# Three-layer adaLN network: attention, Hyena convolution and hybrid-attention mixers with FFNs

A Trainium2 kernel in Tile, and a series of changes to it. Each change is traced through the code, then its result is given.

The kernel keeps the residual `self.x` feature-major in SBUF and multiplies on TensorE with operands split into a high and a low `F32R` part, three matmuls per product in `mm3`. While `hyena_filter` computes eight blocks of filter spectra and stores them to `kspec` in DRAM, the callback `between` uses the gaps to build the first columns of `mod[0]`, load `self.x`, form the gain `n1_0`, run `first_norm` and hand the attention projections to `self.fill`. Those projections are Python generators that `pump` advances a few steps at a time. Tiles of one tag rotate through a fixed number of slots. Every wait is generated by Tile, for reads and writes of the same bytes from the order in which they are traced.

## The inputs

The reference program's inputs, by name, type and shape:

~~~text
x: float32 [1, 512, 1024]
c: float32 [1, 1024]
ada_w: float32 [2, 1024, 6144]
ada_b: float32 [2, 6144]
norm1_g: float32 [2, 1024]
norm2_g: float32 [2, 1024]
final_g: float32 [1024]
attn_w_qkv: float32 [1, 1024, 1536]
attn_w_o: float32 [1, 1024, 1024]
attn_q_gain: float32 [1, 64]
attn_k_gain: float32 [1, 64]
hy_w_in: float32 [1, 1024, 3072]
hy_conv_w: float32 [1, 3, 3072]
hy_conv_b: float32 [1, 3072]
hy_f_w1: float32 [1, 33, 64]
hy_f_b1: float32 [1, 64]
hy_f_w2: float32 [1, 64, 64]
hy_f_b2: float32 [1, 64]
hy_f_w3: float32 [1, 64, 4096]
hy_f_freq: float32 [1, 64]
hy_skip: float32 [1, 2, 1024]
hy_w_out: float32 [1, 1024, 1024]
s5_A_re: float32 [0, 2, 64, 64]
s5_A_im: float32 [0, 2, 64, 64]
s5_log_dt: float32 [0, 2, 64]
s5_B_re: float32 [0, 2, 64, 64, 16]
s5_B_im: float32 [0, 2, 64, 64, 16]
s5_C_re: float32 [0, 2, 64, 16, 64]
s5_C_im: float32 [0, 2, 64, 16, 64]
s5_D: float32 [0, 1024]
s5_w_glu: float32 [0, 1024, 2048]
ffn_w_up: float32 [2, 1024, 5632]
ffn_conv_w: float32 [2, 3, 2816]
ffn_conv_b: float32 [2, 2816]
ffn_w_down: float32 [2, 2816, 1024]
c_2: float32 [1, 1024]
w_ada_2: float32 [1024, 6144]
b_ada_2: float32 [6144]
g_attn_2: float32 [1024]
w_in_2: float32 [1024, 2312]
b_f_2: float32 [8]
sinks_2: float32 [8]
w_out_2: float32 [1024, 1024]
g_mlp_2: float32 [1024]
w_up_2: float32 [1024, 5632]
conv_w_2: float32 [3, 5632]
conv_b_2: float32 [5632]
w_down_2: float32 [2816, 1024]
g_final_2: float32 [1024]
~~~

## The kernel

This version passes the check below. Parts that the changes do not touch are left out, as marked.

~~~python
import itertools
import math
from contextlib import ExitStack
import numpy as np
import concourse.bass as bass
import concourse.tile as tile
from concourse import mybir
F32 = mybir.dt.float32
F32R = mybir.dt.float32r
AF = mybir.ActivationFunctionType
ALU = mybir.AluOpType
AX = mybir.AxisListType.X
P = 128
D = 1024
L = 512
KC = D // P
NF = 22
EPS = 1e-6
NEG = -1e30
HYE = [(0, 0), (1, 0), (0, 1), (1, 1), (2, 0), (0, 2), (1, 2), (2, 1), (0, 3), (1, 3), (2, 2), (2, 3)]
HYB = ["ka", "qa0", "qa1", "v0", "qa2", "v1", "qa3", "kb0", "qb0", "kb1", "qb1", "kb2", "qb2", "kb3", "qb3"]
PSUM = bass.MemoryType.PSUM
HALVES = ((0, 256), (256, 512))
STEPS = (4, 4)
ADA, LAST, NORM, FILL = {-1: (0, 4), 0: (8, 12)}, 0, 0, 1
ROPE = 16
TAGS = [("sc", 2), ("pt", 3), ("sc", 2), ("pt", 3), ("pt", 3)]
VEC = [
    ("ada_b0", 48), ("ada_b1", 48), ("ada_b2", 48),
    ("n1g0", 8), ("n1g1", 8), ("n2g0", 8), ("n2g1", 8), ("fg", 8),
    ("hcw", 72), ("hcb", 24), ("skip", 16),
# ... lines 32 to 35 left out
VOFF = {}
# ... lines 37 to 40 left out
NVEC = _o
class Build:
    def __init__(self, ctx, tc, a):
        self.ctx, self.tc, self.nc, self.a = ctx, tc, tc.nc, a
        self.bg = []
        self.later = []
        self.per_tick = 1
        self.fill = []
        self.made = {}
        self.late = iter(())
        self.wait = 0
        self.begun = None
        self.nt = 3
    def v(self, name, i=0, n=1):
        o, _ = VOFF[name]
        return self.vec[:, o + i : o + i + n]
    def tick(self):
        for _ in range(min(self.per_tick, len(self.bg))):
            self.bg.pop(0)()
    def pump(self, n):
        while n > 0 and self.fill:
            if next(self.fill[0], None) is None:
                self.fill.pop(0)
            else:
                n -= 1
    def need(self, key):
        while key not in self.made:
            self.pump(1)
        return self.made.pop(key)
    def flush(self):
        while self.bg:
            self.bg.pop(0)()
    def split(self, raw, hi, lo, eng=None):
        self.nc.scalar.activation(hi, raw, AF.Copy)
        return (eng or self.nc.vector).tensor_tensor(lo, raw, hi, op=ALU.subtract)
    def raw(self):
        return self.wp.tile([P, 1024], F32, tag="raw", name="raw", bufs=4)
    def stream(self, ap, n):
        parts = {}
        def part(p):
            if p not in parts:
# ... lines 82 to 84 left out
                hi = self.wp.tile([P, 1024], F32R, tag="whi", name="whi", bufs=3)
                lo = self.wp.tile([P, 1024], F32R, tag="wlo", name="wlo", bufs=3)
                last = self.split(raw, hi[:, :w], lo[:, :w])
                parts[p] = (hi, lo)
                with self.tc.issue_after(last.ins):
                    self.tick()
            return parts[p]
        def get(i, m=1):
            hi, lo = part(i // 8)
            o = (i % 8) * P
            return hi[:, o : o + m * P], lo[:, o : o + m * P]
        return get
    def mm3(self, out, lhs, rhs, start, stop):
        mm = self.nc.tensor.matmul
        mm(out, lhs[0], rhs[0], start=start, stop=False)
        mm(out, lhs[0], rhs[1], start=False, stop=False)
        return mm(out, lhs[1], rhs[0], start=False, stop=stop)
    def lin_ps(self, name="lin"):
        return self.psl.tile([P, 512], F32, tag="lin", name=name)
    def psx(self, tag, bufs, dt=F32):
        return self.ps.tile([P, 512], dt, tag=tag, name=tag, bufs=bufs)
    def setup(self):
        nc, tc, ctx = self.nc, self.tc, self.ctx
        self.pp = ctx.enter_context(tc.tile_pool(name="pp", bufs=1))
        self.wp = ctx.enter_context(tc.tile_pool(name="wp", bufs=2))
        self.psl = ctx.enter_context(tc.tile_pool(name="psl", bufs=2, space=PSUM))
        pp = self.pp
        self.vec = pp.tile([P, NVEC], F32, name="vec")
        nc.sync.dma_start(out=self.vec, in_=self.a["vec"])
        self.ident = pp.tile([P, P], F32, name="ident")
        nc.sync.dma_start(out=self.ident, in_=self.a["ident"])
        self.identR = pp.tile([P, P], F32R, name="identR")
        nc.vector.tensor_copy(self.identR, self.ident)
        self.mean1 = pp.tile([P, 1], F32, name="mean1")
        self.ones = pp.tile([P, P], F32, name="ones")
        nc.vector.memset(self.ones, 1.0)
        nc.vector.memset(self.mean1, 1.0 / D)
        self.one = pp.tile([P, 1], F32, name="one")
        nc.vector.memset(self.one, 1.0)
        self.half = pp.tile([P, 16], F32, name="half")
        nc.vector.memset(self.half, -0.5)
        self.x = pp.tile([P, KC, L], F32, name="x")
        self.hh = pp.tile([P, KC, L], F32R, name="hh")
        self.hl = pp.tile([P, KC, L], F32R, name="hl")
        self.mod = [pp.tile([P, 48], F32, name=f"mod{i}") for i in range(3)]
        self.rn = pp.tile([P, 16], F32, name="rn")
        self.G = {}
    def silu_c(self, pool, nm):
        self.cb = pool.tile([P, D], F32, name="cb" + nm)
        self.nc.sync.dma_start(out=self.cb, in_=self.a[nm])
        self.nc.scalar.activation(self.cb, self.cb, AF.Silu)
    def ada_col(self, layer, m, r):
        nc = self.nc
        mod = self.mod[layer]
        nc.vector.scalar_tensor_tensor(
            out=r, in0=r, scalar=1.0, in1=self.cb, op0=ALU.mult, op1=ALU.mult, accum_out=mod[:, m : m + 1]
        )
        if m % 8 == 7:
            nc.vector.tensor_tensor(
                mod[:, m - 7 : m + 1], mod[:, m - 7 : m + 1], self.v(f"ada_b{layer}", m - 7, 8), op=ALU.add
            )
    def ada_tasks(self, layer, js, pool, eng=None, n=1, tags=None):
        ms = [8 * j + i for j in js for i in range(8)]
        raw = {}
        def step(i):
            if i >= n:
                self.ada_col(layer, ms[i - n], raw.pop(i - n))
            if i < len(ms):
                tag = tags[i % n] if tags else "araw"
                raw[i] = pool.tile([P, D], F32, tag=tag, name="ada_raw", bufs=tags.count(tag) if tags else n)
                (eng or self.nc.sync).dma_start(out=raw[i], in_=self.a["ada_w"][layer, ms[i]])
        return [lambda i=i: step(i) for i in range(len(ms) + n)]
    def ada_first(self, ms, cT):
        nc = self.nc
        ps = self.lin_ps("ada")
        for i, m in enumerate(ms):
            r = self.raw()
            nc.sync.dma_start(out=r, in_=self.a["ada_f"][m])
            for k in range(KC):
                nc.tensor.matmul(
                    ps[:, i : i + 1], r[:, k * P : (k + 1) * P], cT[:, k : k + 1], start=k == 0, stop=k == KC - 1
                )
        o, n = ms[0], len(ms)
        nc.vector.tensor_tensor(self.mod[0][:, o : o + n], ps[:, :n], self.v("ada_b0", o, n), op=ALU.add)
    def ada_next(self, m):
        r = self.raw()
        self.nc.sync.dma_start(out=r, in_=self.a["ada_w"][0, m])
        self.ada_col(0, m, r)
    def m(self, layer, j, kc):
        return self.mod[layer][:, j * 8 + kc : j * 8 + kc + 1]
    def gain(self, name, layer, j, gname, times=None):
        nc = self.nc
        t = self.pp.tile([P, 8], F32, name="G" + name)
        nc.vector.scalar_tensor_tensor(
            out=t, in0=self.mod[layer][:, j * 8 : j * 8 + 8], scalar=1.0, in1=self.v(gname, 0, 8),
            op0=ALU.add, op1=ALU.mult,
        )
        if times:
            nc.vector.tensor_tensor(t, t, self.v(times, 0, 8), op=ALU.mult)
        return t
    def sq_add(self, pool, m, t0, t1, ss, scale=None, key="ss"):
        nc = self.nc
        xa = self.x[:, m, t0:t1]
        sc = 1.0 if scale is None else scale
        if m == 0:
            nc.scalar.activation(ss[:, t0:t1], xa, AF.Square, scale=sc)
            return
        sq = pool.tile([P, 512], F32, tag="tmp", name="sq", bufs=self.nt)
        nc.scalar.activation(sq[:, : t1 - t0], xa, AF.Square, scale=sc)
        eng = nc.vector if m >= 6 else nc.gpsimd
        eng.tensor_tensor(ss[:, t0:t1], ss[:, t0:t1], sq[:, : t1 - t0], op=ALU.add)
    def rstd(self, ss, t0, second=None):
        nc = self.nc
        if t0 == 0:
            self.R = self.pp.tile([P, L], F32, tag="R", name="R", bufs=1)
        ps = self.lin_ps("ms")
        n = 2 if second is None else 4
        for i in range(n):
# ... lines 203 to 205 left out
        r = self.pp.tile([P, 4], F32, tag="r", name="r", bufs=2)
        nc.vector.tensor_scalar(r[:, 0:2], ps[:, 0:2], scalar1=EPS, scalar2=None, op0=ALU.add)
        nc.gpsimd.tensor_tensor(r[:, 0:2], r[:, 0:2], self.half[:, 0:2], op=ALU.pow)
        Rt = self.R[:, t0 : t0 + 256]
        outs = [(0, Rt)]
        if second is not None:
            nc.vector.tensor_tensor(r[:, 2:4], ps[:, 2:4], r[:, 0:2], op=ALU.mult)
            nc.vector.tensor_tensor(r[:, 2:4], r[:, 2:4], r[:, 0:2], op=ALU.mult)
            nc.vector.tensor_scalar(r[:, 2:4], r[:, 2:4], scalar1=EPS, scalar2=None, op0=ALU.add)
            nc.gpsimd.tensor_tensor(r[:, 2:4], r[:, 2:4], self.half[:, 0:2], op=ALU.pow)
            nc.vector.tensor_tensor(r[:, 2:4], r[:, 2:4], r[:, 0:2], op=ALU.mult)
            outs = [(2, Rt), (0, second[1])]
        def spread():
            pss = [self.spread(r[:, c : c + 2], out) for c, out in outs]
            return pss[0] if t0 == 0 else Rt
        return spread
    def first_norm(self, pool):
        nc = self.nc
        ps = self.lin_ps("ms")
        for kc in range(KC):
            sq = pool.tile([P, 512], F32, tag="tmp", name="sq", bufs=self.nt)
# ... lines 227 to 231 left out
        r = self.pp.tile([P, 4], F32, tag="r", name="r", bufs=2)
        nc.vector.tensor_scalar(r, ps[:, :4], scalar1=EPS, scalar2=None, op0=ALU.add)
        nc.gpsimd.tensor_tensor(r, r, self.half[:, :4], op=ALU.pow)
        self.R = self.pp.tile([P, L], F32, tag="R", name="R", bufs=1)
# ... lines 236 to 238 left out
    def spread(self, r, out):
        nc = self.nc
        dg = self.pp.tile([P, 256], F32, tag="dg", name="dg", bufs=1)
        for i in range(2):
            nc.vector.tensor_scalar(
                dg[:, i * P : (i + 1) * P], self.ident, scalar1=r[:, i : i + 1], scalar2=None, op0=ALU.mult
            )
        ps = self.lin_ps("rb")
        nc.tensor.matmul(ps[:, :256], self.ones, dg, start=True, stop=True)
        nc.scalar.activation(out, ps[:, :256], AF.Copy)
        return ps[:, :256]
    def make_h(self, r, t0, t1, G, sh):
        nc = self.nc
        for kc in range(KC):
            t = self.pp.tile([P, 256], F32, tag="ht", name="ht", bufs=3)
# ... lines 254 to 266 left out
    def h_rhs(self, kc, t0=0, t1=L):
        return self.hh[:, kc, t0:t1], self.hl[:, kc, t0:t1]
    def m_tile(self, get, b0, nk, rhs, ps, t0, t1, k0=0):
        for k in range(k0, nk):
            ins = self.mm3(ps, get(b0 + k), rhs(k, t0, t1), k == 0, k == nk - 1)
            if t1 - t0 < L:
                self.beside(ins)
# ... lines 274 to 296 left out
    def begin_out(self, ap, n):
        get = self.stream(ap, KC * KC)
        self.begun = get, []
        for m in range(2):
            ps = self.lin_ps()
            self.begun[1].append((ps, n))
            for k in range(n):
                self.mm3(ps, get(m * KC + k), self.h_rhs(k), k == 0, False)
                yield 1
    def beside(self, ins):
        self.wait -= 1
        if self.wait == 0:
            with self.tc.issue_after(ins.ins):
                self.wait = next(self.late, 0)
    def begin_norm(self, steps):
        self.late = steps
        self.wait = next(steps)
    def end_norm(self):
        for _ in self.late:
            pass
    def resid(self, m, ps, t0, t1, gcol):
        self.nc.vector.scalar_tensor_tensor(
            out=self.x[:, m, t0:t1], in0=ps[:, : t1 - t0], scalar=gcol(m), in1=self.x[:, m, t0:t1],
            op0=ALU.mult, op1=ALU.add,
        )
    def ffn(self, layer, after, half, pools):
# ... lines 323 to 326 left out
        ghi = hp.tile([P, NF, L], F32R, name="ghi")
        glo = hp.tile([P, NF, L], F32R, name="glo")
# ... lines 329 to 344 left out
        def full(tile_i, ps):
# ... lines 346 to 349 left out
            t = pool.tile([P, L], F32, tag="tmp", name="ft", bufs=self.nt)
            if causal:
                va = pool.tile([P, L], F32, tag="tmp", name="fva", bufs=self.nt)
# ... lines 353 to 362 left out
        with tc.tile_pool(name="psf", bufs=6, space=PSUM) as self.ps:
            pss = {}
            def tile(n, t0, t1):
                if n not in pss:
                    pss[n] = self.psx("ff", 6)
                self.m_tile(get, n * KC, KC, self.h_rhs, pss[n][:, t0:t1], t0, t1)
# ... lines 369 to 380 left out
    def dft_mat(self, name, pool):
        n = self.a[name].shape[1]
        hi = pool.tile([P, n // 256, 256], F32R, name=name + "h")
        lo = pool.tile([P, n // 256, 256], F32R, name=name + "l")
        for i in range(n // 1024):
            raw = self.raw()
            self.nc.sync.dma_start(out=raw, in_=self.a[name][:, 1024 * i : 1024 * (i + 1)])
            sl = slice(4 * i, 4 * i + 4)
            self.split(raw.rearrange("p (a b) -> p a b", b=256), hi[:, sl], lo[:, sl])
        return hi, lo
    def sines(self, pool, ps, b, out):
        nc = self.nc
        arg = pool.tile([P, L], F32, tag="tmp", name="arg", bufs=self.nt)[:, :256]
        n = pool.tile([P, L], F32, tag="tmp", name="argn", bufs=self.nt)[:, :256]
# ... lines 395 to 406 left out
    def hyena_filter(self, between):
        nc, tc, a = self.nc, self.tc, self.a
        with ExitStack() as c:
            pool = c.enter_context(tc.tile_pool(name="filt", bufs=1))
            self.ps = c.enter_context(tc.tile_pool(name="psfi", bufs=1, space=PSUM))
            zT = pool.tile([P, L], F32, tag="tmp", name="zT", bufs=self.nt)[:66, :256]
            nc.sync.dma_start(out=zT, in_=a["zT"])
            w1 = pool.tile([66, P], F32, name="w1")
            nc.sync.dma_start(out=w1, in_=a["f_w1"])
            w2 = pool.tile([P, P], F32, name="w2")
            nc.sync.dma_start(out=w2, in_=a["f_w2"])
            dec, raw3 = {}, {}
            def load(blk):
                cg = blk // 2
                if cg not in dec:
                    dec[cg] = pool.tile([P, 4, 256], F32, tag="dec", name="dec", bufs=1)
                    nc.sync.dma_start(out=dec[cg], in_=a["decay"][cg])
                raw3[blk] = pool.tile([P, 512], F32, tag="w3r", name="w3r", bufs=1)
                nc.sync.dma_start(out=raw3[blk], in_=a["w3"][blk])
            load(0)
            C = self.dft_mat("dftC", pool)
            ps = self.psx("fp", 2)[:, :256]
            nc.tensor.matmul(ps, w1, zT, start=True, stop=True)
            a1 = pool.tile([P, L], F32, tag="tmp", name="a1", bufs=self.nt)[:, :256]
# ... lines 431 to 433 left out
            a2 = pool.tile([P, L], F32, tag="tmp", name="a2", bufs=self.nt)[:, :256]
            self.sines(pool, ps, self.v("fb2"), a2)
            st = pool.tile([P, L], F32R, name="st")
# ... lines 437 to 441 left out
            for cg in range(4):
                for o in range(2):
# ... lines 444 to 447 left out
                    wsd = pool.tile([P, 512], F32, tag="w3s", name="w3s", bufs=1)
                    nc.gpsimd.tensor_tensor(wsd[:, :256], raw[:, :256], raw[:, 256:], op=ALU.add)
                    nc.gpsimd.tensor_tensor(wsd[:, 256:], raw[:, :256], raw[:, 256:], op=ALU.subtract)
                    wh = pool.tile([P, 512], F32R, tag="w3h", name="w3h", bufs=1)
                    wl = pool.tile([P, 512], F32R, tag="w3l", name="w3l", bufs=1)
                    self.split(wsd, wh, wl)
                    eh = [pool.tile([P, 2, 256], F32R, tag="eh", name="eh", bufs=5) for _ in range(4)]
                    el = [pool.tile([P, 2, 256], F32R, tag="el", name="el", bufs=5) for _ in range(4)]
                    acc = pool.tile([P, 4, 256], F32, tag="kacc", name="kacc", bufs=1)
                    for tt in range(4):
                        q, jh = divmod(tt, 2)
                        ps = self.psx("fp", 2)
                        lt = st.rearrange("p (h j q) -> p q h j", h=2, q=2)[:, q, jh, :]
                        nc.tensor.matmul(ps, lt, wh, start=True, stop=False)
                        nc.tensor.matmul(ps, lt, wl, start=False, stop=True)
                        eo = pool.tile([P, 2, 256], F32, tag="eo", name="eo", bufs=2)
                        nc.vector.tensor_tensor(
# ... lines 465 to 467 left out
                        if tt == 0:
                            r0 = pool.tile([1, 256], F32, tag="row0", name="row0", bufs=1)
                            nc.vector.tensor_tensor(r0, eo[0:1, 0], eo[0:1, 1], op=ALU.add)
                            nc.scalar.activation(
                                eo[0:1], r0.unsqueeze(1).broadcast_to([1, 2, 256]), AF.Copy, scale=0.5
                            )
                        ab = pool.tile([P, 2, 256], F32, tag="ab", name="ab", bufs=1)
                        nc.scalar.activation(ab, eo, AF.Abs)
                        nc.vector.tensor_tensor(acc[:, tt], ab[:, 0], ab[:, 1], op=ALU.max)
                        nc.scalar.activation(eh[tt], eo, AF.Copy)
                        nc.gpsimd.tensor_tensor(el[tt], eo, eh[tt], op=ALU.subtract)
                        self.pump(STEPS[0])
                    ps = self.psx("fr", 1)
                    for ct in range(2):
                        for tt in range(4):
# ... lines 483 to 485 left out
                            )
                    r = self.rn[:, blk * 2 : blk * 2 + 2]
                    nc.vector.tensor_scalar(r, ps[:, 0:2], scalar1=512.0, scalar2=None, op0=ALU.mult)
                    nc.vector.reciprocal(r, r)
                    for ft in range(2):
                        self.pump(STEPS[1])
                        banks = self.spectrum(C, ft, lambda q, jh, part: (
                            eh[q * 2 + jh][:, part], el[q * 2 + jh][:, part]))
                        for q in range(2):
                            ks = pool.tile([P, 512], F32, tag="ks", name="ks", bufs=3)
                            nc.scalar.activation(ks, banks[q], AF.Copy)
                            nc.sync.dma_start(out=self.kspec[blk, ft, :, q * 512 : (q + 1) * 512], in_=ks)
                    between(blk, pool)
    def spectrum(self, C, ft, src):
        Ch, Cl = C
        banks = []
        for q in range(2):
            ps = self.psx("spec", 3)
            for part in range(2):
                for jh in range(2):
                    i = (q * 2 + jh) * 2 + part
                    self.mm3(
                        ps[:, part * 256 : (part + 1) * 256],
                        (Ch[:, i, ft * P : (ft + 1) * P], Cl[:, i, ft * P : (ft + 1) * P]),
                        src(q, jh, part), jh == 0, jh == 1,
                    )
            banks.append(ps)
        return banks
    def token_major(self, get, b0, evac):
        for tt in range(4):
            ps = self.lin_ps()
            for kc in range(KC):
                ins = self.mm3(
# ... lines 519 to 524 left out
    def att_psum(self, c):
        self.ps = c.enter_context(self.tc.tile_pool(name="psatt", bufs=1, space=PSUM))
    def pt_tiles(self, pool):
        return tuple(
            pool.tile([P, 4, 256], F32R, tag="PT" + x, name="PT" + x, bufs=2) for x in "hl"
        )
    def norm_probs(self, pr, sm, n):
        self.nc.gpsimd.tensor_tensor(pr, pr, sm.broadcast_to([P, n]), op=ALU.mult)
    def pv_out(self, ps, head, dst):
        nc = self.nc
        t = self.pp.tile([P, L], F32, tag="R", name="ot", bufs=1)[:64]
        nc.scalar.activation(t, ps[64:], AF.Copy)
        r = 64 * (head % 2)
        self.last = nc.vector.tensor_tensor(dst[r : r + 64, head // 2], ps[:64], t, op=ALU.add)
    def begin_attention(self, c):
        nc, a = self.nc, self.a
        pool = c.enter_context(self.tc.tile_pool(name="att0", bufs=1))
        V2 = pool.tile([P, 4, 4, 128], F32R, name="V2")
        of = pool.tile([P, KC, L], F32, name="of")
        AB = {nm: pool.tile([P, 2, 4, 64], F32, name="AB" + nm) for nm in "kq"}
        self.att = V2, of, AB
        get = self.stream(a["wqkv"], 6 * 16)
        def place(slot):
            return of[:, 2 * slot : 2 * slot + 2].rearrange("p a (b h d) -> p (a b) h d", h=4, d=64)
        def rows(nm, b0, slot, to=None):
            qs = place(slot)
            def evac(tt, ps):
                nc.scalar.activation(qs[:, tt].rearrange("p h d -> p (h d)"), ps[:, :256], AF.Copy)
            yield from self.token_major(get, b0, evac)
            if to is not None:
                self.roped(self.rope_pool, qs, AB[nm[0]], place(to))
                qs = place(to)
            self.made[nm] = qs
        def evac_v(tt, ps):
            pv = ps[:, :256].rearrange("p (h d) -> p h d", h=4)
            nc.scalar.activation(V2[:, tt, :, :64], pv, AF.Copy)
            nc.vector.tensor_tensor(V2[:, tt, :, 64:], pv, V2[:, tt, :, :64], op=ALU.subtract)
        self.q3 = rows("q3", 80, 3)
        return [
            rows("k", 0, 1, 0), rows("q0", 16, 2, 1), self.token_major(get, 32, evac_v), rows("q1", 48, 3, 2),
            rows("q2", 64, 3),
        ]
    def rope_tables(self, pool):
        nc, a = self.nc, self.a
        tb = pool.tile([P, 512], F32, tag="tmp", name="rope", bufs=self.nt)
        cosd, sind = (tb[:, o : o + 128].rearrange("p (t d) -> p t d", t=4) for o in (0, 128))
        nc.sync.dma_start(out=cosd, in_=a["cosd"])
        nc.sync.dma_start(out=sind, in_=a["sind"])
        for nm, g in (("k", tb[:, 256:320]), ("q", tb[:, 320:384])):
            nc.sync.dma_start(out=g, in_=a[nm + "gain"])
            if nm == "q":
                nc.vector.tensor_scalar(g, g, scalar1=0.125, scalar2=None, op0=ALU.mult)
            A, B = self.att[2][nm][:, 0], self.att[2][nm][:, 1]
            def gb(lo):
                return g[:, lo : lo + 32].unsqueeze(1).broadcast_to([P, 4, 32])
            nc.vector.tensor_tensor(A[:, :, :32], cosd, gb(0), op=ALU.mult)
            nc.vector.tensor_tensor(A[:, :, 32:], cosd, gb(32), op=ALU.mult)
            nc.vector.tensor_tensor(B[:, :, 32:], sind, gb(0), op=ALU.mult)
            nc.vector.scalar_tensor_tensor(
                out=B[:, :, :32], in0=sind, scalar=-1.0, in1=gb(32), op0=ALU.mult, op1=ALU.mult
            )
    def roped(self, pool, qs, AB, t1):
# ... lines 587 to 589 left out
        ss = pool.tile([P, 16], F32, tag="qss", name="qss", bufs=2)
        y = pool.tile([P, 16], F32, tag="qy", name="qy", bufs=2)
# ... lines 592 to 595 left out
        A, B = AB[:, 0], AB[:, 1]
        def bc(t, lo, hi):
            return t[:, :, lo:hi].unsqueeze(2).broadcast_to([P, 4, 4, hi - lo])
        nc.vector.tensor_tensor(t1, qs, bc(A, 0, 64), op=ALU.mult)
        for lo in (0, 32):
            t2 = pool.tile([P, L], F32, tag="tmp", name="qt2", bufs=self.nt)
# ... lines 602 to 605 left out
    def attention(self, after, half):
        nc, tc, a = self.nc, self.tc, self.a
        with ExitStack() as c:
            pool = c.enter_context(tc.tile_pool(name="attn", bufs=1))
            self.att_psum(c)
            KH = pool.tile([P, 4, L], F32R, name="KH")
            KL = pool.tile([P, 4, L], F32R, name="KL")
            V2, of, AB = self.att
            def heads_first(src, h):
                pt = self.psx("pt", 3, F32R)
                for tt in range(4):
                    nc.tensor.transpose(
                        pt[:, tt * P : (tt + 1) * P], src[:, tt, h].rearrange("p a d -> p (a d)"), self.identR
                    )
                return pt
            def halves(t1):
                q2 = pool.tile([P, 4, 4, 2, 64], F32R, tag="q2", name="q2", bufs=1)
                nc.scalar.activation(q2[:, :, :, 0], t1, AF.Copy)
                nc.vector.tensor_tensor(q2[:, :, :, 1], t1, q2[:, :, :, 0], op=ALU.subtract)
                return q2
            def queries_T(q2, h):
                t = pool.tile([P, L], F32R, tag="qT", name="qT", bufs=4)
                nc.scalar.activation(t, heads_first(q2, h), AF.Copy)
                return t
# ... lines 630 to 640 left out
            def prepare(kv):
                for i in range(16):
                    j = i if kv < 2 else i - 8
                    if j == 0:
                        q = self.need(f"q{kv + 1}")
                        if kv > 0:
                            t1 = pool.tile([P, 4, 4, 64], F32, tag="qt1", name="qt1", bufs=1)
# ... lines 648 to 657 left out
            def to_rhs(kc, eng=None):
                self.split(of[:, kc], self.hh[:, kc], self.hl[:, kc], eng)
            def last():
                for kc in range(6):
                    to_rhs(kc, nc.gpsimd)
                yield
                yield from self.begin_out(a["wo"], 6)
# ... lines 665 to 676 left out
    def head(self, pool, h, qT, KH, KL, V, of):
        nc = self.nc
        pv = self.psx("pv", 1)
        for b in range(2):
            PTh, PTl = self.pt_tiles(pool)
            for i in range(2):
# ... lines 683 to 687 left out
                nm = pool.tile([P, 1], F32, tag="nm", name="nm", bufs=4)
                sm = pool.tile([P, 1], F32, tag="sm", name="sm", bufs=4)
                nc.vector.tensor_reduce(out=nm, in_=sc, op=ALU.max, axis=AX, negate=True)
                pr = pool.tile([P, L], F32, tag="tmp", name="pr", bufs=self.nt)
# ... lines 692 to 707 left out
    def hyena(self, after, half):
        nc, tc, a = self.nc, self.tc, self.a
        with ExitStack() as c:
            pool = c.enter_context(tc.tile_pool(name="hy", bufs=1))
            self.ps = c.enter_context(tc.tile_pool(name="pshy", bufs=1, space=PSUM))
            zf = pool.tile([P, KC, L], F32, name="zf")
# ... lines 714 to 720 left out
            def tile(i):
                if i < 3:
                    return first[i]
                ps = self.lin_ps()
                self.m_tile(get, i * KC, KC, self.h_rhs, ps, 0, L)
                return ps
            def branch(part, cg):
                if part == 0:
                    dst = zf[:, 2 * cg : 2 * cg + 2]
                else:
                    dst = pool.tile([P, 2, L], F32, tag="xg", name="xg", bufs=3)
# ... lines 732 to 748 left out
            C = self.dft_mat("dftC", pool)
# ... lines 750 to 769 left out
    def long_conv(self, pool, C, Ge, z, cg, o, gate):
        nc = self.nc
        blk = cg * 2 + o
        zTh = pool.tile([P, 4, 256], F32R, tag="zTh", name="zTh", bufs=1)
        zTl = pool.tile([P, 4, 256], F32R, tag="zTl", name="zTl", bufs=1)
# ... lines 775 to 784 left out
        for ft in range(2):
            K = pool.tile([P, 2, 2, 256], F32, tag="K", name="K", bufs=2)
            nc.sync.dma_start(out=K.rearrange("p a b c -> p (a b c)"), in_=self.kspec[blk, ft])
            KS = pool.tile([P, 2, 256], F32, tag="KS", name="KS", bufs=1)
            nc.gpsimd.tensor_tensor(KS, K[:, 0], K[:, 1], op=ALU.add)
            nc.gpsimd.tensor_tensor(K[:, 1], K[:, 0], K[:, 1], op=ALU.subtract)
            KSD = [KS, K[:, 1]]
            def t512(nm):
                return pool.tile([P, 2, 256], F32, tag="cv", name=nm, bufs=8)
            banks = self.spectrum(C, ft, lambda q, jh, part: (zTh[:, q * 2 + jh], zTl[:, q * 2 + jh]))
            ev = pool.tile([P, 512], F32, tag="tmp", name="ev", bufs=self.nt)
# ... lines 796 to 807 left out
            PMh = pool.tile([P, 2, 512], F32R, tag="PMh", name="PMh", bufs=2)
            PMl = pool.tile([P, 2, 512], F32R, tag="PMl", name="PMl", bufs=2)
# ... lines 810 to 834 left out
    def hybrid(self, after, half):
        nc, tc, a = self.nc, self.tc, self.a
        with ExitStack() as c:
            pool = c.enter_context(tc.tile_pool(name="hyb", bufs=1))
            self.att_psum(c)
            bfs = pool.tile([P, 16], F32, name="bfs")
            nc.sync.dma_start(out=bfs, in_=a["bfs"])
            V2 = pool.tile([P, 4, 10, 128], F32R, name="V2")
            of = pool.tile([P, KC, L], F32, name="of")
            ls = pool.tile([P, 4, 8], F32, name="ls")
            get = self.stream(a["whyb"], 48 + 13 * KC)
            def ev(h0, n, c0):
                def evac(tt, ps):
                    pv = ps[:, c0 : c0 + n * 64].rearrange("p (h d) -> p h d", h=n)
                    nc.scalar.activation(V2[:, tt, h0 : h0 + n, :64], pv, AF.Copy)
                    nc.vector.tensor_tensor(
                        V2[:, tt, h0 : h0 + n, 64:], pv, V2[:, tt, h0 : h0 + n, :64], op=ALU.subtract
                    )
                return evac
            def ev_last(tt, ps):
                ev(8, 2, 120)(tt, ps)
                nc.vector.tensor_tensor(ls[:, tt], ps[:, 248:256], bfs[:, :8], op=ALU.add)
# ... lines 857 to 867 left out
            sT = pool.tile([P, 384], F32R, name="sT")
            fT = pool.tile([P, 384], F32R, name="fT")
            nc.vector.tensor_copy(sT, cst[:, :384])
            nc.vector.tensor_copy(fT, cst[:, 384:768])
            sel = pool.tile([40, 8], F32, name="sel")
            nc.vector.tensor_tensor(sel, self.ident[:40, 0:8], self.ident[:40, 32:40], op=ALU.add)
            t = pool.tile([P, 4, 8], F32, name="lst")
# ... lines 875 to 878 left out
            Fq = pool.tile([P, 4, 8], F32, name="Fq")
# ... lines 880 to 888 left out
            FK = pool.tile([40, L], F32R, name="FK")
# ... lines 890 to 894 left out
            def q_stack(ps):
                out = []
                for j in range(2):
                    t = pool.tile([P, L], F32R, tag="qT", name="qT", bufs=6)
# ... lines 899 to 905 left out
            def k_stack(ps, tag):
                out = []
                for j in range(2):
                    bufs = 4 if tag == "kb" else 2
                    h = pool.tile([P, L], F32R, tag="H" + tag, name="KH", bufs=bufs)
                    lo = pool.tile([P, L], F32R, tag="L" + tag, name="KL", bufs=bufs)
# ... lines 912 to 918 left out
            def proj(nm):
                b0 = seq.index(nm)
                ps = self.lin_ps()
                for k in range(KC):
                    self.mm3(ps, get(starts[b0] + k), self.h_rhs(k, 0, L), k == 0, k == KC - 1)
                    if k == KC - 1:
                        self.made[nm] = k_stack(ps, nm[:2]) if nm[0] == "k" else q_stack(ps)
                    yield 1
            def values(i):
                yield from self.token_major(get, starts[seq.index(f"v{i}")], ev(i * 4, 4, 0))
                self.made[f"v{i}"] = True
# ... lines 930 to 958 left out
    def swa_head(self, pool, h, qT, K, V2, sT, bfs, of):
        nc = self.nc
        KH, KL = K
        kv = 8 + h // 4
        sink = bfs[:, 8 + h : 9 + h]
        slope = pool.tile([P, P], F32R, tag="slope", name="slope", bufs=1)
        nc.scalar.activation(slope, self.ident, AF.Copy, scale=2.0 ** -(h + 1))
        nm = pool.tile([P, 4], F32, tag="nm4", name="nm4", bufs=2)
        sm = pool.tile([P, 4], F32, tag="sm4", name="sm4", bufs=2)
        es = pool.tile([P, 4], F32, tag="es4", name="es4", bufs=2)
        po = self.psx("pv", 1)
        for b in range(2):
# ... lines 971 to 990 left out
            pr = pool.tile([P, L], F32, tag="tmp", name="pr", bufs=self.nt)
# ... lines 992 to 1024 left out
    def fox_head(self, pool, h, qT, K, V2, fT, sel, FK, Fq, of):
        nc = self.nc
        KH, KL = K
        po = self.psx("pv", 1)
        row = pool.tile([40, 128], F32R, tag="selh", name="selh", bufs=2)
        nc.gpsimd.tensor_copy(row, sel[:, h : h + 1].broadcast_to([40, 128]))
        for b in range(2):
# ... lines 1032 to 1035 left out
            for qts in ((0, 1),) if b == 0 else ((2,), (3,)):
                n, m = max(256, (qts[-1] + 1) * P), len(qts)
                sc = self.psx("sc", 2)
                for i, qt in enumerate(qts):
# ... lines 1040 to 1042 left out
                    nc.tensor.matmul(s, q, KL[:, :n], start=False, stop=False)
                    nc.tensor.matmul(s, row, FK[:, :n], start=False, stop=False)
                    tb = fT[:, 128:384] if qt == 0 else fT[:, 0:256]
                    nc.tensor.matmul(s[:, n - 256 :], self.identR, tb, start=False, stop=True)
                nb = pool.tile([P, 2], F32, tag="nm", name="nm", bufs=4)[:, :m]
                sm = pool.tile([P, 2], F32, tag="sm", name="sm", bufs=4)[:, :m]
# ... lines 1049 to 1054 left out
                pr = pool.tile([P, L], F32, tag="tmp", name="pr", bufs=self.nt)
                for i in range(m):
                    nc.scalar.activation(
                        pr[:, i * n : (i + 1) * n], sc[:, i * n : (i + 1) * n], AF.Exp, bias=nb[:, i : i + 1],
                        accum_out=sm[:, i : i + 1],
                    )
                nc.vector.reciprocal(sm, sm)
                pv = pr[:, : m * n].rearrange("p (i k) -> p i k", i=m)
                nc.gpsimd.tensor_tensor(pv, pv, sm.unsqueeze(2).broadcast_to([P, m, n]), op=ALU.mult)
                pt = self.psx("pt", 3)
                for kt in range(m * n // P):
# ... lines 1066 to 1079 left out
            for kt in range(nk):
                nc.tensor.matmul(o, V2[:, kt, h], PTh[:, kt], start=kt == 0, stop=False)
                nc.tensor.matmul(o, V2[:, kt, h], PTl[:, kt], start=False, stop=kt == nk - 1)
            yield 1
        self.pv_out(po, 8 + h, of)
    def run(self):
        nc, tc, a, ctx = self.nc, self.tc, self.a, self.ctx
        self.setup()
        self.kspec = nc.dram_tensor("kspec", [8, 2, P, 1024], F32).ap()
        ss = self.pp.tile([P, L], F32, name="ss")
        def between(i, pool):
            for m in ADA.get(i, ()):
                self.ada_first(range(m, m + 4), cT)
            if i == LAST:
                nc.sync.dma_start(out=self.x, in_=a["xT"])
                self.G["n1_0"] = self.gain("n1_0", 0, 1, "n1g0")
            if i == NORM:
                self.first_norm(pool)
            if i == FILL:
                self.rope_tables(pool)
                self.rope_pool = pool
                self.fill = fill
                self.bg = [lambda m=m: self.ada_next(m) for m in range(16, 40)]
                self.per_tick = 2
        cp = ctx.enter_context(ExitStack())
        p = cp.enter_context(tc.tile_pool(name="cp", bufs=1))
        cT = p.tile([P, KC], F32, name="cT")
        nc.sync.dma_start(out=cT, in_=a["cT"])
        nc.scalar.activation(cT, cT, AF.Silu)
        self.silu_c(p, "c")
        ca = ctx.enter_context(ExitStack())
        fill = self.begin_attention(ca)
        self.hyena_filter(between)
        def after(pool):
            return lambda m, t0, t1: self.sq_add(pool, m, t0, t1, ss)
        def to_h(key, layer, j, gname):
            def half(pool):
                def go(t0, t1):
                    if t0 == 0:
                        self.G[key] = self.gain(key, layer, j + 1, gname)
                    def steps():
                        yield 5
                        spread = self.rstd(ss, t0)
                        yield 7
                        r = spread()
                        self.make_h(r, t0, t1, self.G[key], lambda k: self.m(layer, j, k))
                    return steps()
                return go
# ... lines 1128 to 1131 left out
        with ExitStack() as c:
            pool = c.enter_context(tc.tile_pool(name="f0", bufs=1))
            hp = c.enter_context(tc.tile_pool(name="f0h", bufs=1))
            self.bg += self.ada_tasks(0, (5,), pool, nc.gpsimd, 2) + self.ada_tasks(1, range(6), pool, nc.gpsimd, 2)
            self.per_tick = 1
            self.nt = 3
            self.ffn(0, after(pool), to_h("n1_1", 1, 0, "n1g1")(pool), (pool, hp))
        cp.close()
        self.nt = 2
        self.hyena(after, to_h("n2_1", 1, 3, "n2g1"))
        self.nt = 2
        with ExitStack() as c:
            pool = c.enter_context(tc.tile_pool(name="f1", bufs=1))
            hp = c.enter_context(tc.tile_pool(name="f1h", bufs=1))
            self.silu_c(pool, "c_2")
            self.bg += self.ada_tasks(2, range(6), pool, nc.gpsimd, 2)
            self.per_tick = 1
            s2 = pool.tile([P, L], F32, name="s2")
            def after1(m, t0, t1):
                self.sq_add(pool, m, t0, t1, ss)
                self.sq_add(pool, m, t0, t1, s2, scale=self.v("fg", m))
            def half1(t0, t1):
                if t0 == 0:
                    self.G["n1_2"] = self.gain("n1_2", 2, 1, "gattn", times="fg")
                def steps():
                    yield 5
                    spread = self.rstd(ss, t0, second=(s2, ss[:, t0:t1]))
                    yield 13
                    r = spread()
                    self.make_h(r, t0, t1, self.G["n1_2"], lambda k: self.m(2, 0, k))
                return steps()
            self.ffn(1, after1, half1, (pool, hp))
        def scale_x(kc):
            nc.vector.scalar_tensor_tensor(
                out=self.x[:, kc], in0=self.x[:, kc], scalar=self.v("fg", kc), in1=ss, op0=ALU.mult, op1=ALU.mult
            )
# ... lines 1168 to 1183 left out
        with ExitStack() as c:
            pool = c.enter_context(tc.tile_pool(name="f2", bufs=1))
            hp = c.enter_context(tc.tile_pool(name="f2h", bufs=1))
            self.ffn(2, after(pool), half2, (pool, hp))
            self.end_norm()
def _dft():
    f = np.arange(256) + 0.5
    C = np.zeros((128, 8, 256), np.float32)
    G = np.zeros((128, 8, 256), np.float32)
# ... lines 1193 to 1201 left out
def _constants():
# ... lines 1203 to 1222 left out
    decay = np.exp((-t * deltas[None, :]).astype(f32).astype(np.float64)).astype(f32)
    decay = decay.reshape(2, 128, 2, 4, 256).transpose(3, 1, 2, 0, 4).reshape(4, 128, 1024)
    C, G = _dft()
    i = np.arange(P)
# ... lines 1227 to 1242 left out
def _blocks(w, cols=P):
    K, M = w.shape
    return w.reshape(K // P, P, M // cols, cols).transpose(1, 2, 0, 3).reshape(P, -1)
def _vec(inp):
    def fm(a):
        return np.asarray(a).reshape(-1, P).T
    def twice(a):
        return np.tile(np.asarray(a).reshape(-1, 1), (2, 1))
    parts = {
        "ada_b0": fm(inp["ada_b"][0]), "ada_b1": fm(inp["ada_b"][1]),
        "ada_b2": fm(inp["b_ada_2"]), "n1g0": fm(inp["norm1_g"][0]), "n1g1": fm(inp["norm1_g"][1]),
        "n2g0": fm(inp["norm2_g"][0]), "n2g1": fm(inp["norm2_g"][1]), "fg": fm(inp["final_g"]),
        "hcw": fm(inp["hy_conv_w"][0]), "hcb": fm(inp["hy_conv_b"][0]), "skip": fm(inp["hy_skip"][0]),
        "fcw0": fm(inp["ffn_conv_w"][0]), "fcw1": fm(inp["ffn_conv_w"][1]),
        "fcb0": fm(inp["ffn_conv_b"][0]), "fcb1": fm(inp["ffn_conv_b"][1]),
        "gattn": fm(inp["g_attn_2"]), "gmlp": fm(inp["g_mlp_2"]), "cw2": fm(inp["conv_w_2"]),
        "cb2": fm(inp["conv_b_2"]), "gfin": fm(inp["g_final_2"]),
        "f1": twice(inp["hy_f_freq"]), "fb1": twice(inp["hy_f_b1"]), "fb2": twice(inp["hy_f_b2"]),
    }
    return np.concatenate([parts[n] for n, _ in VEC], axis=1)
def _layouts(inp):
    inp = {k: np.asarray(v) for k, v in inp.items()}
    d = {}
    d["xT"] = inp["x"][0].T.reshape(KC, P, L).transpose(1, 0, 2)
    d["vec"] = _vec(inp)
    w = np.concatenate([inp["ada_w"], inp["w_ada_2"][None]])
    d["ada_w"] = w.transpose(0, 2, 1).reshape(3, 48, P, D)
    d["ada_f"] = w[0, :, :2048].reshape(KC, P, 16, P).transpose(2, 1, 0, 3).reshape(16, P, D)
    d["cT"] = inp["c"][0].reshape(KC, P).T
    for nm in ("c", "c_2"):
        d[nm] = np.broadcast_to(inp[nm], (P, D))
    perm = np.concatenate([np.arange(0, 64, 2), np.arange(1, 64, 2)])
    w = inp["attn_w_qkv"][0]
    qk = w[:, :1280].reshape(D, 20, 64)[:, :, perm].reshape(D, 1280)
    w = np.concatenate([qk[:, 1024:], qk[:, :256], w[:, 1280:], qk[:, 256:1024]], axis=1)
    d["wqkv"] = _blocks(w, 256)
    for nm in ("q", "k"):
        d[nm + "gain"] = np.broadcast_to(inp[f"attn_{nm}_gain"][0][perm], (P, 64))
    d["wo"] = _blocks(inp["attn_w_o"][0])
    w = inp["hy_w_in"][0].reshape(D, 3, 4, 256)
    d["hwin"] = _blocks(np.concatenate([w[:, p, cg] for p, cg in HYE], axis=1))
    d["hwout"] = _blocks(inp["hy_w_out"][0])
    for nm in ("f_w1", "f_w2"):
        w = inp["hy_" + nm][0]
        zero = np.zeros_like(w)
        d[nm] = np.block([[w, zero], [zero, w]])
    w3 = inp["hy_f_w3"][0].reshape(64, 2, 2, 4, 256).transpose(3, 1, 0, 2, 4).reshape(8, 64, 512)
    d["w3"] = np.concatenate([w3, w3], axis=1)
    for l in range(3):
        up = inp["ffn_w_up"][l] if l < 2 else inp["w_up_2"]
        dn = inp["ffn_w_down"][l] if l < 2 else inp["w_down_2"]
        d[f"wup{l}"] = up.reshape(KC, P, 2, NF, P).transpose(1, 3, 2, 0, 4).reshape(P, -1)
        d[f"wdn{l}"] = _blocks(dn)
    w = inp["w_in_2"]
    qa, ka, va, qb, kb, vb, fb = np.split(w, [512, 640, 768, 1280, 1792, 2304], axis=1)
    tok = np.concatenate([vb, va, fb], axis=1)
    b = lambda t, i: t[:, i * P : (i + 1) * P]
    src = {"ka": ka, "v0": tok[:, :256], "v1": tok[:, 256:512]}
    for i in range(4):
# ... lines 1302 to 1304 left out
    )
    d["wout2"] = _blocks(inp["w_out_2"])
    d["bfs"] = np.broadcast_to(np.concatenate([inp["b_f_2"], inp["sinks_2"]]), (P, 16))
    return d
def kernel(**inputs):
    import concourse.bacc as bacc
    from concourse.bass_utils import run_bass_kernel_spmd
    arrays = {k: np.ascontiguousarray(v) for k, v in {**_layouts(inputs), **_constants()}.items()}
    nc = bacc.Bacc("TRN2", target_bir_lowering=False, num_devices=1)
    aps = {
        k: nc.dram_tensor(k, v.shape, mybir.dt.from_np(v.dtype), kind="ExternalInput").ap() for k, v in arrays.items()
    }
    aps["out"] = nc.dram_tensor("out", (P, KC, L), F32, kind="ExternalOutput").ap()
# ... lines 1318 to 1323 left out
~~~

## The check

Each version is built for the chip and then run in the instruction-level simulator with its race detector on. The run must end, and the outputs must be finite and agree with the reference within bounds. A version can fail by a data race (a PSUM bank conflict among them), a semaphore race, a deadlock, NaN or inf, wrong values, a read of memory that it has not written, or a refusal by the build. The simulator fills memory that was never written with NaN and refuses most reads of bytes that still belong to an earlier tile. Tile gives a tile its slot at its first write; tiles of one tag take their slots in the order in which the code first writes them, while other ready work may be reordered; a deadlock over slots is found when the kernel is built.

## Change 1, to the kernel above

~~~diff
--- before.py
+++ after.py
@@ -22,7 +22,7 @@
 PSUM = bass.MemoryType.PSUM
 HALVES = ((0, 256), (256, 512))
 STEPS = (4, 4)
-ADA, LAST, NORM, FILL = {-1: (0, 4), 0: (8, 12)}, 0, 0, 1
+ADA, LAST, NORM, FILL = {0: range(8), 1: range(8, 16)}, 0, 1, 1
 ROPE = 16
 TAGS = [("sc", 2), ("pt", 3), ("sc", 2), ("pt", 3), ("pt", 3)]
 VEC = [
@@ -133,12 +133,16 @@
         self.cb = pool.tile([P, D], F32, name="cb" + nm)
         self.nc.sync.dma_start(out=self.cb, in_=self.a[nm])
         self.nc.scalar.activation(self.cb, self.cb, AF.Silu)
-    def ada_col(self, layer, m, r):
+    def ada_col(self, layer, m, r, pool=False):
         nc = self.nc
         mod = self.mod[layer]
-        nc.vector.scalar_tensor_tensor(
-            out=r, in0=r, scalar=1.0, in1=self.cb, op0=ALU.mult, op1=ALU.mult, accum_out=mod[:, m : m + 1]
-        )
+        if pool:
+            nc.gpsimd.tensor_tensor(r, r, self.cb, op=ALU.mult)
+            nc.scalar.activation(r, r, AF.Copy, accum_out=mod[:, m : m + 1])
+        else:
+            nc.vector.scalar_tensor_tensor(
+                out=r, in0=r, scalar=1.0, in1=self.cb, op0=ALU.mult, op1=ALU.mult, accum_out=mod[:, m : m + 1]
+            )
         if m % 8 == 7:
             nc.vector.tensor_tensor(
                 mod[:, m - 7 : m + 1], mod[:, m - 7 : m + 1], self.v(f"ada_b{layer}", m - 7, 8), op=ALU.add
@@ -154,22 +158,10 @@
                 raw[i] = pool.tile([P, D], F32, tag=tag, name="ada_raw", bufs=tags.count(tag) if tags else n)
                 (eng or self.nc.sync).dma_start(out=raw[i], in_=self.a["ada_w"][layer, ms[i]])
         return [lambda i=i: step(i) for i in range(len(ms) + n)]
-    def ada_first(self, ms, cT):
-        nc = self.nc
-        ps = self.lin_ps("ada")
-        for i, m in enumerate(ms):
-            r = self.raw()
-            nc.sync.dma_start(out=r, in_=self.a["ada_f"][m])
-            for k in range(KC):
-                nc.tensor.matmul(
-                    ps[:, i : i + 1], r[:, k * P : (k + 1) * P], cT[:, k : k + 1], start=k == 0, stop=k == KC - 1
-                )
-        o, n = ms[0], len(ms)
-        nc.vector.tensor_tensor(self.mod[0][:, o : o + n], ps[:, :n], self.v("ada_b0", o, n), op=ALU.add)
-    def ada_next(self, m):
+    def ada_first(self, m, pool=False):
         r = self.raw()
         self.nc.sync.dma_start(out=r, in_=self.a["ada_w"][0, m])
-        self.ada_col(0, m, r)
+        self.ada_col(0, m, r, pool)
     def m(self, layer, j, kc):
         return self.mod[layer][:, j * 8 + kc : j * 8 + kc + 1]
     def gain(self, name, layer, j, gname, times=None):
@@ -1089,7 +1081,7 @@
         ss = self.pp.tile([P, L], F32, name="ss")
         def between(i, pool):
             for m in ADA.get(i, ()):
-                self.ada_first(range(m, m + 4), cT)
+                self.ada_first(m, m % 3 == 2)
             if i == LAST:
                 nc.sync.dma_start(out=self.x, in_=a["xT"])
                 self.G["n1_0"] = self.gain("n1_0", 0, 1, "n1g0")
@@ -1099,14 +1091,10 @@
                 self.rope_tables(pool)
                 self.rope_pool = pool
                 self.fill = fill
-                self.bg = [lambda m=m: self.ada_next(m) for m in range(16, 40)]
+                self.bg = [lambda m=m: self.ada_first(m) for m in range(16, 40)]
                 self.per_tick = 2
         cp = ctx.enter_context(ExitStack())
-        p = cp.enter_context(tc.tile_pool(name="cp", bufs=1))
-        cT = p.tile([P, KC], F32, name="cT")
-        nc.sync.dma_start(out=cT, in_=a["cT"])
-        nc.scalar.activation(cT, cT, AF.Silu)
-        self.silu_c(p, "c")
+        self.silu_c(cp.enter_context(tc.tile_pool(name="cp", bufs=1)), "c")
         ca = ctx.enter_context(ExitStack())
         fill = self.begin_attention(ca)
         self.hyena_filter(between)
@@ -1267,8 +1255,6 @@
     d["vec"] = _vec(inp)
     w = np.concatenate([inp["ada_w"], inp["w_ada_2"][None]])
     d["ada_w"] = w.transpose(0, 2, 1).reshape(3, 48, P, D)
-    d["ada_f"] = w[0, :, :2048].reshape(KC, P, 16, P).transpose(2, 1, 0, 3).reshape(16, P, D)
-    d["cT"] = inp["c"][0].reshape(KC, P).T
     for nm in ("c", "c_2"):
         d[nm] = np.broadcast_to(inp[nm], (P, D))
     perm = np.concatenate([np.arange(0, 64, 2), np.arange(1, 64, 2)])
~~~

The change computes the first sixteen `mod[0]` columns one by one with `ada_col`, some through GpSimd and ScalarE, drops `cT` and `ada_f`, and reschedules `ADA` and `NORM`. Two things are to be checked: whether `ada_col`'s ScalarE `accum_out` leaves in `mod` the same sum as the VectorE form, and whether `mod[0][:, 8:16]` is complete, `ada_b0` included, when `gain` reads it for `n1_0`.

With `pool` set, GpSimd's `tensor_tensor` leaves the 1024 products in `r`, and `nc.scalar.activation(r, r, AF.Copy, accum_out=mod[:, m : m + 1])` copies and sums them. The Trainium skill, page "ScalarE activation tables: per-element evaluation and per-set limits", states that the accumulator output adds the fp32 results along the free dimension. `m % 3 == 2` sends columns 2, 5, 8, 11 and 14 this way. The VectorE form sums the same products, so the two agree up to rounding.

`self.gain("n1_0", 0, 1, "n1g0")` has `j` equal to 1 and reads `self.mod[layer][:, j * 8 : j * 8 + 8]`, columns 8 to 15. It stands under `if i == LAST`, and `LAST` is 0. In that call `ADA` gives `range(8)`, so columns 0 to 7 are written, with their bias at `m` = 7. Columns 8 to 15 sit under key 1: their eight sums and the bias add at `m` = 15 are traced one block later. Tile keeps those writes behind the earlier read. All eight columns that `gain` takes as `in0` are read before they hold anything.

Verdict: it reads memory that it has not written, or goes out of bounds.

Result: the version read memory that it had not written, or went out of bounds.

~~~text
RuntimeError: Attempt to read data for sbuf tensor mod0_81 (id: 16) accessed memory that's uninitialized
~~~

## Change 2, to the kernel above

~~~diff
--- before.py
+++ after.py
@@ -22,7 +22,7 @@
 PSUM = bass.MemoryType.PSUM
 HALVES = ((0, 256), (256, 512))
 STEPS = (4, 4)
-ADA, LAST, NORM, FILL = {-1: (0, 4), 0: (8, 12)}, 0, 0, 1
+ADA, LAST, NORM, FILL = {0: (0, 4), 1: (8, 12)}, 1, 1, 1
 ROPE = 16
 TAGS = [("sc", 2), ("pt", 3), ("sc", 2), ("pt", 3), ("pt", 3)]
 VEC = [
@@ -494,7 +494,7 @@
                         for q in range(2):
                             ks = pool.tile([P, 512], F32, tag="ks", name="ks", bufs=3)
                             nc.scalar.activation(ks, banks[q], AF.Copy)
-                            nc.sync.dma_start(out=self.kspec[blk, ft, :, q * 512 : (q + 1) * 512], in_=ks)
+                            nc.scalar.dma_start(out=self.kspec[blk, ft, :, q * 512 : (q + 1) * 512], in_=ks)
                     between(blk, pool)
     def spectrum(self, C, ft, src):
         Ch, Cl = C
~~~

The change moves the `ada_first` groups, the load of `self.x`, the `n1_0` gain and `first_norm` to later `between` calls, and issues the `kspec` stores from the scalar queue. Two things are to be checked: whether `mod[0][:, 0:16]` and `self.x` are written before `gain` and `first_norm` read them, and whether each `kspec` store finishes before its `ks` slot is rewritten and `long_conv` loads that block.

`between` tests in the printed order: the `ADA` loop, `if i == LAST`, `if i == NORM`, `if i == FILL`. Block 0 traces the groups 0 to 3 and 4 to 7, block 1 the groups 8 to 11 and 12 to 15. Each `ada_first` ends in a `tensor_tensor` that writes four columns of `mod[0]` with `ada_b0` added, sixteen in all. Below that loop, block 1 loads `self.x`, calls `gain` on columns 8 to 15 and then `first_norm`. Every read has its write traced ahead, and Tile makes it wait.

`ks` has 3 slots for 8 × 2 × 2 = 32 stores. A store is an accessor of its slot, so the copy three tiles later waits for that store's completion. `long_conv` loads `self.kspec[blk, ft]`, which two 512-column stores fill. The Trainium skill, page "DMA: Bandwidth & Descriptors", states that a shared queue does not order two DMAs and that the completion semaphore does. Issuing the stores from the scalar queue therefore gives up no order: Tile records the read after write and the load waits for both stores.

Verdict: it passes the check.

Result: the version passed the check.

## Change 3, on top of change 2

This one passes the check and is taken as given; a later change starts from it.

~~~diff
--- before.py
+++ after.py
@@ -22,7 +22,7 @@
 PSUM = bass.MemoryType.PSUM
 HALVES = ((0, 256), (256, 512))
 STEPS = (4, 4)
-ADA, LAST, NORM, FILL = {0: (0, 4), 1: (8, 12)}, 1, 1, 1
+ADA, LAST, NORM, FILL = {0: range(8), 1: range(8, 16)}, 1, 2, 2
 ROPE = 16
 TAGS = [("sc", 2), ("pt", 3), ("sc", 2), ("pt", 3), ("pt", 3)]
 VEC = [
@@ -133,12 +133,16 @@
         self.cb = pool.tile([P, D], F32, name="cb" + nm)
         self.nc.sync.dma_start(out=self.cb, in_=self.a[nm])
         self.nc.scalar.activation(self.cb, self.cb, AF.Silu)
-    def ada_col(self, layer, m, r):
+    def ada_col(self, layer, m, r, pool=False):
         nc = self.nc
         mod = self.mod[layer]
-        nc.vector.scalar_tensor_tensor(
-            out=r, in0=r, scalar=1.0, in1=self.cb, op0=ALU.mult, op1=ALU.mult, accum_out=mod[:, m : m + 1]
-        )
+        if pool:
+            nc.gpsimd.tensor_tensor(r, r, self.cb, op=ALU.mult)
+            nc.scalar.activation(r, r, AF.Copy, accum_out=mod[:, m : m + 1])
+        else:
+            nc.vector.scalar_tensor_tensor(
+                out=r, in0=r, scalar=1.0, in1=self.cb, op0=ALU.mult, op1=ALU.mult, accum_out=mod[:, m : m + 1]
+            )
         if m % 8 == 7:
             nc.vector.tensor_tensor(
                 mod[:, m - 7 : m + 1], mod[:, m - 7 : m + 1], self.v(f"ada_b{layer}", m - 7, 8), op=ALU.add
@@ -154,22 +158,10 @@
                 raw[i] = pool.tile([P, D], F32, tag=tag, name="ada_raw", bufs=tags.count(tag) if tags else n)
                 (eng or self.nc.sync).dma_start(out=raw[i], in_=self.a["ada_w"][layer, ms[i]])
         return [lambda i=i: step(i) for i in range(len(ms) + n)]
-    def ada_first(self, ms, cT):
-        nc = self.nc
-        ps = self.lin_ps("ada")
-        for i, m in enumerate(ms):
-            r = self.raw()
-            nc.sync.dma_start(out=r, in_=self.a["ada_f"][m])
-            for k in range(KC):
-                nc.tensor.matmul(
-                    ps[:, i : i + 1], r[:, k * P : (k + 1) * P], cT[:, k : k + 1], start=k == 0, stop=k == KC - 1
-                )
-        o, n = ms[0], len(ms)
-        nc.vector.tensor_tensor(self.mod[0][:, o : o + n], ps[:, :n], self.v("ada_b0", o, n), op=ALU.add)
-    def ada_next(self, m):
+    def ada_first(self, m, pool=False):
         r = self.raw()
         self.nc.sync.dma_start(out=r, in_=self.a["ada_w"][0, m])
-        self.ada_col(0, m, r)
+        self.ada_col(0, m, r, pool)
     def m(self, layer, j, kc):
         return self.mod[layer][:, j * 8 + kc : j * 8 + kc + 1]
     def gain(self, name, layer, j, gname, times=None):
@@ -1089,7 +1081,7 @@
         ss = self.pp.tile([P, L], F32, name="ss")
         def between(i, pool):
             for m in ADA.get(i, ()):
-                self.ada_first(range(m, m + 4), cT)
+                self.ada_first(m, m % 3 == 2)
             if i == LAST:
                 nc.sync.dma_start(out=self.x, in_=a["xT"])
                 self.G["n1_0"] = self.gain("n1_0", 0, 1, "n1g0")
@@ -1099,14 +1091,10 @@
                 self.rope_tables(pool)
                 self.rope_pool = pool
                 self.fill = fill
-                self.bg = [lambda m=m: self.ada_next(m) for m in range(16, 40)]
+                self.bg = [lambda m=m: self.ada_first(m) for m in range(16, 40)]
                 self.per_tick = 2
         cp = ctx.enter_context(ExitStack())
-        p = cp.enter_context(tc.tile_pool(name="cp", bufs=1))
-        cT = p.tile([P, KC], F32, name="cT")
-        nc.sync.dma_start(out=cT, in_=a["cT"])
-        nc.scalar.activation(cT, cT, AF.Silu)
-        self.silu_c(p, "c")
+        self.silu_c(cp.enter_context(tc.tile_pool(name="cp", bufs=1)), "c")
         ca = ctx.enter_context(ExitStack())
         fill = self.begin_attention(ca)
         self.hyena_filter(between)
@@ -1267,8 +1255,6 @@
     d["vec"] = _vec(inp)
     w = np.concatenate([inp["ada_w"], inp["w_ada_2"][None]])
     d["ada_w"] = w.transpose(0, 2, 1).reshape(3, 48, P, D)
-    d["ada_f"] = w[0, :, :2048].reshape(KC, P, 16, P).transpose(2, 1, 0, 3).reshape(16, P, D)
-    d["cT"] = inp["c"][0].reshape(KC, P).T
     for nm in ("c", "c_2"):
         d[nm] = np.broadcast_to(inp[nm], (P, D))
     perm = np.concatenate([np.arange(0, 64, 2), np.arange(1, 64, 2)])
~~~

## Change 4, to the kernel above

~~~diff
--- before.py
+++ after.py
@@ -22,7 +22,7 @@
 PSUM = bass.MemoryType.PSUM
 HALVES = ((0, 256), (256, 512))
 STEPS = (4, 4)
-ADA, LAST, NORM, FILL = {-1: (0, 4), 0: (8, 12)}, 0, 0, 1
+ADA, LAST, NORM, FILL = {-1: (0, 4), 0: (8, 12)}, 0, 1, 1
 ROPE = 16
 TAGS = [("sc", 2), ("pt", 3), ("sc", 2), ("pt", 3), ("pt", 3)]
 VEC = [
~~~

The change moves the `first_norm` call from the `between` call of block 0 to that of block 1, leaving the other schedule constants alone. Two things are to be checked: whether `hh` and `hl` are written before any generator in `fill` reads them through `h_rhs`, and whether the `tmp` and `lin` slots that `first_norm` takes are released by their earlier users without a circular wait.

`begin_attention` opens a pool, names tiles and creates generators; the generators' bodies start when `pump` calls `next(self.fill[0], None)`. `self.fill` is an empty list from `__init__` until `between` executes `self.fill = fill` under `if i == FILL`, in block 1. In that same call `if i == NORM` stands above it, so the whole of `first_norm` is traced before any generator can be advanced; the first `pump` that finds work is in block 2. Its inputs are ready too: `ADA` puts columns 0 to 7 at key -1 and 8 to 15 at key 0, and `self.x` and `n1_0` come in block 0.

`lin` has 2 slots. The four `ada` tiles come first, each read by the `tensor_tensor` that closes its `ada_first`, which works on DMA data and `cT`. The `ms` tile is fifth and waits for the third of them, whose reader is traced a block earlier. In `tmp`, with 3 slots, `zT`, `a1`, `a2` and the tiles of `sines` are taken ahead of `for cg in range(4)`, the `sq` tiles follow, and `rope_tables` takes its tile after them. What `first_norm` waits for needs nothing from it, so no circle closes.

Verdict: it passes the check.

Result: the version passed the check.

## Change 5, on top of change 3

~~~diff
--- before.py
+++ after.py
@@ -22,7 +22,7 @@
 PSUM = bass.MemoryType.PSUM
 HALVES = ((0, 256), (256, 512))
 STEPS = (4, 4)
-ADA, LAST, NORM, FILL = {0: range(8), 1: range(8, 16)}, 1, 2, 2
+ADA, LAST, NORM, FILL = {-1: (0, 4), 0: (8, 12)}, 0, 0, 1
 ROPE = 16
 TAGS = [("sc", 2), ("pt", 3), ("sc", 2), ("pt", 3), ("pt", 3)]
 VEC = [
~~~

The change sets `ADA`, `LAST`, `NORM` and `FILL` to `{-1: (0, 4), 0: (8, 12)}, 0, 0, 1`, while `ada_first` still takes a single column index. Two things are to be checked: whether the `ada_first` calls write every column of `mod[0][:, 0:16]` that `gain` and `first_norm` use, and whether the `m % 8 == 7` branch of `ada_col` adds `ada_b0` before those reads.

In the version it starts from, `ada_first(self, m, pool=False)` loads one weight block and calls `ada_col` once, which writes the single column `mod[:, m : m + 1]`. The loop `for m in ADA.get(i, ())` passes each entry as that index. The tuples `(0, 4)` and `(8, 12)` therefore name four columns, not four groups of four: 0 and 4 at key -1, 8 and 12 at key 0. With `LAST` = 0, `gain` follows the loop in block 0 and reads `self.mod[layer][:, j * 8 : j * 8 + 8]` with `j` = 1. Of columns 8 to 15, only 8 and 12 have been written; the other six are empty.

The bias add needs `m % 8 == 7`. The four indices leave 0, 4, 0 and 4, so the branch is never taken and no `ada_b0` reaches any of these columns. That is a second fault, but a wrong value would show only in a comparison of outputs. `first_norm` stands below `gain` in the same call. The read of the six empty columns in `gain` comes first.

Verdict: it reads memory that it has not written, or goes out of bounds.

Result: the version read memory that it had not written, or went out of bounds.

~~~text
RuntimeError: Attempt to read data for sbuf tensor mod0_81 (id: 16) accessed memory that's partially uninitialized
~~~
